# A change to a kernel

A Trainium2 kernel in Tile. Each change is traced through the code before it is run; then its result is given, and at the end why.

## The inputs

From the reference program:

~~~python
D_MODEL = 2048
BATCH = 1
SEQ = 256
DEPTH = 1
CHUNK = 64
QUERY_BLOCK = 128
SB_HEADS = 8
SB_HEAD_DIM = 128
MLA_HEADS = 8
MLA_NOPE_DIM = 128
MLA_ROPE_DIM = 64
MLA_V_DIM = 128
MLA_Q_RANK = 768
MLA_KV_RANK = 512
N_BRANCHES = 2
D_FF = -(-8 * D_MODEL // (3 * 256)) * 256
ROPE_THETA = 10000.0
NORM_EPS = 1e-6
NEG_INF = -1e30
SB_WIDTH = SB_HEADS * SB_HEAD_DIM
MLA_QK_DIM = MLA_NOPE_DIM + MLA_ROPE_DIM
IN_WIDTHS = [SB_WIDTH, SB_WIDTH, SB_WIDTH, MLA_Q_RANK, MLA_KV_RANK, MLA_ROPE_DIM, N_BRANCHES * D_MODEL]
D_IN = int(sum(IN_WIDTHS))
IN_OFFSETS = [int(o) for o in np.cumsum(IN_WIDTHS)[:-1]]
DA_HEADS = 4
DA_HD = 64
DA_W = DA_HEADS * 2 * DA_HD
SW_HEADS = 8
SW_KV = 2
SW_HD = 64
WINDOW = 128
SW_QW = SW_HEADS * SW_HD
SW_KW = SW_KV * SW_HD
MB_HEADS = 8
MB_HD = 64
MB_W = MB_HEADS * MB_HD
MB_BLOCK = 256
MB_TOPK = 3
MB_CHUNK = 32
Q_BLOCK = 128
N_BUCKETS = 32
MAX_DIST = 128
N_ATT_HEADS = DA_HEADS + SW_HEADS + MB_HEADS
N_BRANCH = 3
D_FF_2 = 5632
CONV_W = 3
def setup_inputs(seed=0):
    out = dict(first_inputs(seed))
    for name, value in second_inputs(seed + 1).items():
        if name != "x":
            out[name + "_2"] = value
    return out
def setup_inputs(seed=0):
    import zlib
    import numpy as np
    out = dict(_drawn_inputs(seed))
    spreads = {}
    factors = {'lam_q1_2': 153.881,
     'lam_k1_2': 2.769,
     'diff_subln_g_2': 18.718,
     'sinks_2': 44.238,
     'pre_mix_g_2': 3.103,
     'post_mix_g_2': 5.252,
     'pre_ffn_g_2': 4.31,
     'post_ffn_g_2': 68.028,
     'conv_b_2': 4.388,
     'lam_q2_2': 8.0,
     'lam_k2_2': 7.381}
    for name, (base, spread) in spreads.items():
        noise = np.random.default_rng([zlib.crc32(name.encode()), seed]).standard_normal(out[name].shape)
        drawn = base * np.exp(spread * noise) if base else spread * noise
        out[name] = __import__('jax').numpy.asarray(drawn.astype(out[name].dtype))
    for name, factor in factors.items():
        out[name] = (out[name] * factor).astype(out[name].dtype)
    return out
~~~

## The kernel

This version passes the check below. Parts that the changes do not touch are left out, as marked.

~~~python
import math
from contextlib import ExitStack
import numpy as np
import concourse.bass as bass
import concourse.bacc as bacc
import concourse.tile as tile
from concourse import mybir
from concourse.bass_utils import run_bass_kernel_spmd
F32 = mybir.dt.float32
F32R = mybir.dt.float32r
BF16 = mybir.dt.bfloat16
I32 = mybir.dt.int32
AF = mybir.ActivationFunctionType
OP = mybir.AluOpType
PSUM = bass.MemoryType.PSUM
P = 128
T = 256
NT = T // P
D = 2048
KD = D // P
FF = 5632
KF = FF // P
EPS = 1e-6
BIG = 1e30
LAM_INIT = 0.8 - 0.6 * math.exp(-0.3 * 0)
MAGIC = 1.5 * 2.0**23
def _two_pi():
    parts, rest = [], 2 * math.pi
    for i in range(4):
        step = 2.0 ** (-9 - 12 * i)
        c = math.floor(rest / step) * step
        parts.append(c)
        rest -= c
    return parts
TWO_PI = _two_pi()
G_BUFS = 64
PIECE = 1024
LOOK_DMA = 7
LOOK_SPLIT = 3
class Groups:
    def __init__(self):
        self.names, self.arrays, self.sizes = {}, {}, {}
    def add(self, key, w, col_groups):
        flat, where, off = [], [], 0
        k = w.shape[0] // P
        w3 = w.reshape(k, P, w.shape[1])
        for cols in col_groups:
            width = sum(b - a for a, b in cols)
            offs = []
            pk = PIECE // width
            for k0 in range(0, k, pk):
                kn = min(pk, k - k0)
                part = np.concatenate([w3[k0 : k0 + kn, :, a:b] for a, b in cols], axis=2)
                flat.append(np.ascontiguousarray(part.transpose(1, 0, 2)).reshape(-1))
                offs.append((off, k0, kn))
                off += P * kn * width
            where.append((width, offs))
        self.arrays["w_" + key] = np.concatenate(flat)
        self.sizes[key] = where
def heads(a, n, step, width, off=0):
    return [(a + i * step + off, a + i * step + off + width) for i in range(n)]
def span(a, n, w=512):
    return [[(a + i * w, a + (i + 1) * w)] for i in range(n)]
def column(v):
    return np.ascontiguousarray(v.reshape(-1, P).T)
def lay_out(x):
    g = Groups()
    w1 = x["w_in"][0]
    g.add(
        "in1",
        w1,
        [[(3072, 3584)], [(3584, 3840), (4352, 4416)], [(3840, 4352)]]
        + span(2048, 2) + span(0, 4, 256) + span(1024, 4, 256) + span(4416, 16, 256),
    )
    uq = [heads(384 * i, 2, 192, 128) for i in range(4)] + [heads(0, 8, 192, 64, 128)]
    g.add("uq", x["w_uq"][0], uq)
    ukv = [heads(h * 256, 2, 256, 128) for h in (0, 2, 4, 6)] + [heads(h * 256, 4, 256, 128, 128) for h in (0, 4)]
    g.add("ukv", x["w_ukv"][0], ukv)
    g.add("osb", x["w_o_sb"][0], span(0, 8, 256))
    g.add("omla", x["w_o_mla"][0], span(0, 8, 256))
    g.add("out1", x["w_out"][0], span(0, 4))
    both = [[(i * P, i * P + P), (FF + i * P, FF + i * P + P)] for i in range(KF)]
    g.add("gu", x["w_gate_up"][0], both)
    g.add("dn1", x["w_down"][0], span(0, 4))
    w2 = x["w_in_2"][0]
    swq = [[(1536 + h * 64, 1536 + h * 64 + 64) for i in ii for h in (i, 4 + i)] for ii in ((0, 1), (2, 3))]
    g.add(
        "in2",
        w2,
        span(0, 4, 256) + span(1024, 1) + swq + [[(2048, 2304)]]
        + span(2304, 4, 256) + span(3328, 1) + span(3840, 24, 256),
# ... lines 92 to 120 left out
    )
    a["lams"] = np.ascontiguousarray(
        np.concatenate([x["lam_q1_2"][0], x["lam_k1_2"][0], x["lam_q2_2"][0], x["lam_k2_2"][0], x["sinks_2"][0]])
    ).reshape(1, -1)
# ... lines 125 to 129 left out
def consts(a):
# ... lines 131 to 139 left out
    a["c_freq"] = np.tile(inv_freq(half)[None, :], (P, 1))
# ... lines 141 to 148 left out
def inv_freq(half):
    bits = FREQ_BITS
    assert len(bits) == half
    return np.array(bits, np.uint32).view(np.float32)
FREQ_BITS = [
# ... lines 154 to 158 left out
BUCKET_EDGES = [
# ... lines 160 to 162 left out
def rel_bucket(d):
    return np.searchsorted(np.array(BUCKET_EDGES), d, side="right") - 1
class Group:
    def __init__(self, key, idx, act, evac, kind="w", pre=None, hook=None, after=None):
        self.key, self.idx, self.act, self.evac = key, idx, act, evac
        self.kind, self.pre, self.hook, self.after = kind, pre, hook, after
        self.twin = self.of = self.ps = self.started = None
class Net:
    def __init__(self, ctx, tc, dram, sizes, colpos, out):
        self.tc, self.nc = tc, tc.nc
        self.dram, self.sizes, self.colpos, self.out = dram, sizes, colpos, out
        pool = lambda name, bufs, **k: ctx.enter_context(tc.tile_pool(name=name, bufs=bufs, **k))
# ... lines 175 to 177 left out
        self.mpool = pool("m", 4)
        self.gpool = pool("g", G_BUFS)
        self.pm = pool("pm", 4, space=PSUM)
        self.pa = pool("pa", 4, space=PSUM)
# ... lines 182 to 186 left out
    def name(self, s):
        self.n += 1
        return f"{s}_{self.n}"
    def g(self, s="g", dt=F32, shape=(P, 512)):
        return self.gpool.tile(list(shape), dt, tag="g", name=self.name(s))
    def pair(self, s):
        t = self.g(s, F32R)
        return t[:, 0:T], t[:, T : 2 * T], t
    def aux(self, s="aux"):
        return self.pa.tile([P, 512], F32, tag="aux", name=self.name(s))
    def small(self, w=2, s="st"):
        t = self.spool.tile([P, 16], F32, tag="st", name=self.name(s))
        return t[:, 0:w]
    def const(self, shape, s, dt=F32):
        return self.cpool.tile(list(shape), dt, name=s)
    def col(self, name, i):
        c = self.colpos[name] + i
        return self.colv[:, c : c + 1]
    def add_side(self, gens):
        self.queue.extend(gens)
    def step(self, width=2):
        while len(self.active) < width and self.queue:
            self.active.append(self.queue.pop(0))
        if self.active:
            gen = self.active.pop(0)
            try:
                next(gen)
                self.active.append(gen)
            except StopIteration:
                pass
    def drain_side(self):
        self.flush_tail()
        while self.active or self.queue:
            self.step()
    def add_tail(self, gen, after=None):
        self.tail.append((gen, after))
    def tail_step(self):
        old, self.tail = self.tail, []
        for gen, after in old:
            try:
                next(gen)
                self.tail.append((gen, after))
            except StopIteration:
                if after:
                    after()
    def flush_tail(self):
        while self.tail:
            self.tail_step()
    def load_piece(self, i):
# ... lines 236 to 244 left out
        raw = self.wpool.tile([P, PIECE], F32, tag="raw", name=self.name("raw"))
# ... lines 246 to 248 left out
    def load_x(self, j):
        for t in range(NT):
            c = slice(j * 512, (j + 1) * 512)
            self.nc.sync.dma_start(self.res[:, t, c], self.dram["x_nat"][:, t, c])
    def split_piece(self, i):
        raw, n, kn, width = self.raws.pop(i)
        hi = self.wpool.tile([P, PIECE], F32R, tag="hi", name=self.name("hi"))
        lo = self.wpool.tile([P, PIECE], F32R, tag="lo", name=self.name("lo"))
        self.nc.scalar.copy(hi[:, :n], raw[:, :n])
        self.nc.vector.tensor_tensor(lo[:, :n], raw[:, :n], hi[:, :n].bitcast(F32), op=OP.subtract)
        self.wts[i] = tuple(t[:, :n].rearrange("p (k c) -> p k c", k=kn) for t in (hi, lo)) + (width,)
    def load_ahead(self, i):
        while self.dma_at < min(len(self.order), i + LOOK_DMA + 1):
            self.load_piece(self.dma_at)
            self.dma_at += 1
    def split_ahead(self, i):
        while self.split_at < min(len(self.order), i + LOOK_SPLIT + 1):
            self.split_piece(self.split_at)
            self.split_at += 1
    def pieces(self, g):
        return len(self.sizes[g.key][g.idx][1])
    def run(self, groups):
# ... lines 271 to 280 left out
        slot = 0
        for i, (g, kp) in enumerate(self.order):
            self.load_ahead(i)
            if kp == 0:
                if g.pre:
                    g.pre()
                g.ps = [self.pm.tile([P, 512], F32, tag="mm", name=self.name("mm")) for _ in range(2)]
# ... lines 288 to 294 left out
                slot += 1
            if last:
                gen = g.evac(g.ps)
                if gen is not None:
                    self.add_tail(gen, g.after)
                elif g.after:
                    g.after()
            self.tail_step()
            self.step()
    def hook_of(self, g):
        return g.hook or (g.of.hook if g.of else None)
    def multiply(self, g, kp, wt, last):
        hi, lo, width = wt
        kn, ps = hi.shape[1], g.ps
        k0 = self.sizes[g.key][g.idx][1][kp][1]
        for kk in range(kn):
            xh, xl, both = g.act(k0 + kk)
            end = last and kk == kn - 1
            jobs = []
            nw = {"w": width // P, "a": 0, "m": 1}[g.kind]
            for n in range(nw):
                cs = slice(n * P, (n + 1) * P)
                jobs.append((n * 512, 2 * T, hi[:, kk, cs], both, False))
                jobs.append((n * 512 + T, T, lo[:, kk, cs], xh, end))
            cn = width - nw * P
            if cn:
                for t in range(NT):
                    ts = slice(t * P, (t + 1) * P)
                    o = t * 512 if g.kind == "a" else 512 + t * cn
                    for w, x in ((hi, xh), (lo, xh), (hi, xl)):
                        jobs.append((o, cn, x[:, ts], w[:, kk, nw * P :], end and x is xl))
            for o, on, lhs, rhs, stop in jobs:
                start = o // 512 not in g.started
                g.started.add(o // 512)
                self.nc.tensor.matmul(
                    ps[o // 512][:, o % 512 : o % 512 + on], lhsT=lhs, rhs=rhs, start=start, stop=stop, skip_group_check=True
                )
class Blocks(Net):
    def setup(self):
        nc, d = self.nc, self.dram
        self.cmat = self.const([P, 768], "cmat")
        self.colv = self.const([P, d["colv"].shape[1]], "colv")
        self.ident = self.cmat[:, 0:128]
        self.low = self.cmat[:, 128:256]
        self.neg1 = self.cmat[:, 256:384]
        self.mla_mask = self.cmat[:, 512:768]
        self.ident_bf = self.const([P, P], "ident_bf", BF16)
        self.strict_bf = self.const([P, P], "strict_bf", BF16)
        self.mhalf = self.const([P, 2], "mhalf")
        self.ones = self.const([P, 1], "ones")
        self.res = self.const([P, NT, D], "res")
        self.rbc = self.const([P, T], "rbc")
        self.rbq = self.const([P, T], "rbq")
        self.sums = self.const([P, NT, 4], "sums")
        self.pos = self.const([P, NT], "pos", I32)
        self.lams = self.const([P, 264], "lams")
        self.freq = self.g("freq")[:, 0:32]
        nc.scalar.preload_act_table_set("trig_and_small")
        nc.sync.dma_start(self.ident, d["c_mat"][:, 0:128])
        nc.scalar.dma_start(self.colv[:, 0:KD], d["colv"][:, 0:KD])
        nc.gpsimd.dma_start(self.pos, d["pos"])
        nc.gpsimd.dma_start(self.freq, d["c_freq"])
        nc.gpsimd.dma_start(self.lams, d["lams"][0:1, :].partition_broadcast(P))
        nc.vector.memset(self.mhalf, -0.5)
        nc.vector.memset(self.ones, 1.0)
    def cast_masks(self):
        self.nc.vector.tensor_copy(self.ident_bf, self.ident)
        self.nc.vector.tensor_copy(self.strict_bf, self.cmat[:, 384:512])
    def rstd(self, ss, n, w=NT):
        y, r = self.small(w), self.small(w, "r")
        self.nc.vector.tensor_scalar(y, ss, 1.0 / n, EPS, op0=OP.mult, op1=OP.add)
        self.nc.gpsimd.tensor_tensor(r, y, self.mhalf[:, 0:w], op=OP.pow)
        return r
    def sum_sq(self, src, acc):
        junk = self.g("junk")
        self.nc.scalar.activation(junk[:, 0 : src.shape[-1]], src, AF.Square, accum_out=acc)
    def stats(self, j):
        for t in range(NT):
            self.sum_sq(self.res[:, t, j * 512 : (j + 1) * 512], self.sums[:, t, j : j + 1])
    def total(self, n):
        ss = self.small()
        self.nc.vector.tensor_reduce(ss, self.sums, axis=mybir.AxisListType.X, op=OP.add)
        return self.rstd(ss, n)
    def diagonal(self, r):
        diag = self.mpool.tile([P, T], F32, tag="m", name=self.name("dg"))
        for t in range(NT):
            self.nc.vector.tensor_scalar(
                diag[:, t * P : (t + 1) * P], self.ident, r[:, t : t + 1], -1.0, op0=OP.mult, op1=OP.mult
            )
        return diag
    def broadcast_r(self, diag, qscale):
        nc = self.nc
        ps = self.aux("rb")
        nc.tensor.matmul(ps[:, 0:T], lhsT=self.neg1, rhs=diag, start=True, stop=True)
        nc.scalar.copy(self.rbc, ps[:, 0:T])
        if qscale is not None:
            nc.vector.tensor_scalar(self.rbq, ps[:, 0:T], qscale, None, op0=OP.mult)
    def split_act(self, dst, src, scale=None):
        nc = self.nc
        hi, lo = dst[0:2]
        if scale is None:
            nc.scalar.copy(hi, src)
            nc.vector.tensor_tensor(lo, src, hi.bitcast(F32), op=OP.subtract)
        else:
            nc.scalar.activation(hi, src, AF.Copy, scale=scale)
            nc.vector.scalar_tensor_tensor(lo, src, scale, hi.bitcast(F32), op0=OP.mult, op1=OP.subtract)
    def normed_tile(self, k, gname):
        ps = self.aux("tr")
        for t in range(NT):
            self.nc.tensor.transpose(ps[:, t * P : (t + 1) * P], self.res[:, t, k * P : (k + 1) * P], self.ident)
        u = self.pair("u")
        self.split_act(u, ps[:, 0:T], self.col(gname, k))
        return u
    def load_rows(self, i):
        self.gain = [self.g("gain") for _ in range(4)]
        for j in range(4):
            src = self.dram["rows"][i : i + 1, j * 512 : (j + 1) * 512].partition_broadcast(P)
            self.nc.gpsimd.dma_start(self.gain[j], src)
    def post_evac(self, j):
        def f(ps):
            tiles = [self.g("mg") for _ in range(NT)]
            for t in range(NT):
                self.sum_sq(ps[t], self.sums[:, t, j : j + 1])
                v = 1 - t
                self.nc.vector.tensor_tensor(tiles[v], ps[v], self.gain[j], op=OP.mult)
            self.gain[j] = None
            self.mg[j] = tiles
        return f
    def residual(self, j, r, t, half=None, dve=True):
        h = self.res[:, t, j * 512 : (j + 1) * 512]
        m = self.mg[j][t]
        if half is not None:
            h, m = (x[:, half * 256 : half * 256 + 256] for x in (h, m))
        if dve:
            self.nc.vector.scalar_tensor_tensor(h, m, r[:, t : t + 1], h, op0=OP.mult, op1=OP.add)
        else:
            self.nc.scalar.activation(m, m, AF.Copy, scale=r[:, t : t + 1])
            self.nc.gpsimd.tensor_tensor(h, h, m, op=OP.add)
    def renorm(self, first, gname, qscale, update=True, twin=None):
        self.u = [None] * KD
        if twin:
            first.twin, twin.of = twin, first
        units = {0: 1, 1: 2, 3: 3} if twin else {0: 1, 2: 2, 4: 3}
        sums = {1: 0, 3: 1, 4: 2, 5: 3}
        def unit(q):
            if update and q == 0:
                for half in range(2):
                    for t in range(NT):
                        self.residual(q, self.rpost, t, half)
            for k in range(4 * q, 4 * q + 4):
                self.u[k] = self.normed_tile(k, gname)
        def pre():
            self.r_ready = False
            if update:
                self.rpost = self.total(D)
            unit(0)
            ready(1)
        def ready(q):
            if update and q < 4:
                self.residual(q, self.rpost, 1, dve=False)
                self.residual(q, self.rpost, 0)
        def late():
            for q in range(4):
                self.stats(q)
                yield
            self.rpre = self.total(D)
            yield from broadcast()
        def broadcast():
            diag = self.diagonal(self.rpre)
            yield
            self.broadcast_r(diag, qscale)
            self.r_ready = True
        def hook(p):
            if p in units:
                unit(units[p])
                ready(units[p] + 1)
            if p == 5 and twin:
                self.add_tail(late())
            if not twin:
                if p in sums:
                    self.stats(sums[p])
                if p == 6:
                    self.rpre = self.total(D)
                if p == 7:
                    self.add_tail(broadcast())
        first.pre, first.hook = pre, hook
    def put_o(self, ps, name, scale=None):
        o = self.pair(name)
        self.split_act(o, ps[:, 0:T], scale)
        return o
    def stick_head(self, h):
        nc = self.nc
        q, k = self.sq[h], self.sk[h]
        v = [self.sv[h // 4][t][:, (h % 4) * P : (h % 4) * P + P] for t in range(NT)]
        z = self.aux("z")
        nc.tensor.matmul(z[:, 0:T], lhsT=k[:, 0:P], rhs=q, start=True, stop=False, skip_group_check=True)
        nc.tensor.matmul(z[:, T:384], lhsT=k[:, P:T], rhs=q[:, P:T], start=False, stop=False, skip_group_check=True)
        for c in (0, T):
            nc.tensor.matmul(z[:, c : c + P], lhsT=self.ident_bf, rhs=self.strict_bf, start=False, stop=False, skip_group_check=True)
        zz = z[:, 0:384]
        a = self.g("a")[:, 0:384]
        nc.scalar.activation(a, zz, AF.Abs)
        nc.scalar.activation(a, a, AF.Exp, scale=-1.0)
        nc.scalar.activation(a, a, AF.Ln, bias=self.ones)
        sp = self.g("sp")[:, 0:384]
        nc.vector.scalar_tensor_tensor(sp, zz, 0.0, a, op0=OP.max, op1=OP.add)
        yield
        nc.tensor.matmul(zz, lhsT=self.low, rhs=sp, start=False, stop=False, skip_group_check=True)
        nc.tensor.matmul(z[:, P:T], lhsT=self.neg1, rhs=sp[:, T:384], start=False, stop=True, skip_group_check=True)
        w = self.g("w")[:, 0:384]
        nc.scalar.activation(w, zz, AF.Exp)
        yield
        self.o_sb[h] = self.put_o(self.weigh(v, w), "osb")
    def weigh(self, v, w, ps=None, rows=slice(0, P)):
        nc = self.nc
        ps = self.aux("o") if ps is None else ps
        nc.tensor.matmul(ps[rows, 0:T], lhsT=v[0], rhs=w[:, 0:T], start=True, stop=False, skip_group_check=True)
        nc.tensor.matmul(ps[rows, P:T], lhsT=v[1], rhs=w[:, T:384], start=False, stop=True, skip_group_check=True)
        return ps
    def scores(self, parts, mask, floor=None):
        nc = self.nc
        s = self.aux("s")
        for c, w, qs, start in ((0, T, slice(P, T), True), (T, P, slice(0, P), False)):
            for i, (q, k) in enumerate(parts):
                nc.tensor.matmul(
                    s[:, c : c + w], lhsT=q[:, qs], rhs=k[:, 0:w], start=start and i == 0,
                    stop=i == len(parts) - 1, skip_group_check=True,
                )
        e = self.g("e")
        mn = self.small()
        for i, (c, w) in enumerate(((0, T), (T, P))):
# ... lines 526 to 528 left out
            )
        if floor is not None:
            nc.vector.tensor_scalar(mn, mn, floor, None, op0=OP.min)
        sm = self.small()
# ... lines 533 to 537 left out
    def divide(self, e, c):
        for i, (a, w) in enumerate(((0, T), (T, P))):
            self.nc.vector.tensor_scalar(e[:, a : a + w], e[:, a : a + w], c[:, i : i + 1], None, op0=OP.mult)
    def turn(self, e):
        nc = self.nc
        ps = self.aux("pt")
        for dst, src in ((0, 2), (1, 0), (2, 1)):
            nc.tensor.transpose(ps[:, dst * P : (dst + 1) * P], e[:, src * P : (src + 1) * P], self.ident)
        pt = self.g("pt")[:, 0:384]
        nc.vector.tensor_copy(pt, ps[:, 0:384])
        return pt
    def inverse(self, sm):
        c = self.small()
        self.nc.vector.reciprocal(c, sm)
        return c
    def mla_head(self, h):
        b = slice(64 * (h % 2), 64 * (h % 2) + 64)
        parts = [(self.mq[h], self.mk[h]), (self.mqr[h // 2][b], self.kr[b])]
        e, _, sm = self.scores(parts, self.mla_mask)
        self.divide(e, self.inverse(sm))
        yield
        w = self.turn(e)
        yield
        v = [self.mv[h // 4][t][:, (h % 4) * P : (h % 4) * P + P] for t in range(NT)]
        self.o_mla[h] = self.put_o(self.weigh(v, w), "omla")
    def bias_tile(self, h):
        m = self.mpool.tile([P, T], F32, tag="m", name=self.name("m"))
        src = bass.AP(self.bias.tensor, self.bias.offset + h * P * 384 + 127, [[383, P], [1, T]])
        self.nc.gpsimd.dma_start(m, src)
        return m
    def diff_head(self, h):
# ... lines 569 to 589 left out
        v = [self.dv[t][:, h * P : (h + 1) * P] for t in range(NT)]
        ps = self.aux("on")
        for j, (lhs, val, start) in enumerate(((w[:, 0:P], v[0], True), (w[:, P:T], v[0], False), (w[:, T:384], v[1], False))):
            c = P * min(j, 1)
            nc.tensor.matmul(ps[:, c : c + P], lhsT=lhs, rhs=val, start=start, stop=j != 1, skip_group_check=True)
        ss = self.small()
        for t in range(NT):
            self.sum_sq(ps[:, t * P : (t + 1) * P], ss[:, t : t + 1])
        r = self.rstd(ss, P)
        on = self.g("on")
        for t in range(NT):
            nc.vector.tensor_scalar(on[:, t * P : (t + 1) * P], ps[:, t * P : (t + 1) * P], r[:, t : t + 1], None, op0=OP.mult)
        yield
        po = self.aux("ot")
        for t in range(NT):
            nc.tensor.transpose(po[:, t * P : (t + 1) * P], on[:, t * P : (t + 1) * P], self.ident)
        self.o_a[h] = self.put_o(po, "oa", self.subg)
    def soft_pair(self, qs, ks, masks, vs, out, i, name, floors=None, sinks=None):
# ... lines 608 to 622 left out
        for j in range(2):
            ws.append(self.turn(es[j]))
            yield
        ps = self.aux("o")
        for j in range(2):
            self.weigh(vs[j], ws[j], ps, slice(64 * j, 64 * j + 64))
        out[i] = self.put_o(ps, name)
    def evac_rows(self, store, i, scale=None):
        def f(ps):
            tiles = []
            for t in range(NT):
                o = self.g("nat")
                if scale is None:
                    self.nc.scalar.copy(o, ps[t])
                else:
                    self.nc.scalar.activation(o, ps[t], AF.Copy, scale=self.rpre[:, t : t + 1])
                tiles.append(o)
            store[i] = tiles
        return f
    def gather(self, ps, name, scale=None, n=2):
        nc = self.nc
        low, o = self.g("low"), self.g(name)
        for i in range(n):
            c = slice(i * T, (i + 1) * T)
            a, b = ps[i][:, 0:T], ps[i][:, T : 2 * T]
            if scale is None:
                nc.scalar.copy(low[:, c], b)
                nc.vector.tensor_tensor(o[:, c], a, low[:, c], op=OP.add)
            else:
                nc.scalar.mul(low[:, c], b, scale)
                nc.vector.scalar_tensor_tensor(o[:, c], a, scale, low[:, c], op0=OP.mult, op1=OP.add)
        return o
    def scale_r(self, o, rb, n=2):
        o3 = o[:, 0 : n * T].rearrange("p (n t) -> p n t", n=n)
        self.nc.gpsimd.tensor_tensor(o3, o3, rb[:, None, :].to_broadcast([P, n, T]), op=OP.mult)
    def gathered(self, ps, name, rb, n=2):
        o = self.gather(ps, name, n=n)
        yield
        while not self.r_ready:
            yield
        self.scale_r(o, rb, n)
        return o
    def evac_cols(self, store, i, mult):
        def f(ps):
            if mult is None or isinstance(mult, float):
                o = self.gather(ps, "tr", mult)
            else:
                o = yield from self.gathered(ps, "tr", mult)
            for n in range(2):
                store[2 * i + n] = o[:, n * T : (n + 1) * T]
            store["pair", i] = o
        return f
    def rope_tables(self):
        nc = self.nc
        posf = self.const([P, NT], "posf")
        for _ in range(10):
            yield
        nc.vector.tensor_copy(posf, self.pos)
        self.cast_masks()
        self.trig = self.const([P, 2, NT * 32], "trig")
        r, n, nh = (self.g("rp")[:, 0 : NT * 32] for _ in range(3))
        for t in range(NT):
            nc.vector.tensor_scalar(r[:, t * 32 : (t + 1) * 32], self.freq, posf[:, t : t + 1], None, op0=OP.mult)
        def rounded(dst, src, scale):
            nc.vector.tensor_scalar(dst, src, scale, MAGIC, op0=OP.mult, op1=OP.add)
            nc.vector.tensor_scalar(dst, dst, MAGIC, None, op0=OP.subtract)
        def take(m, c):
            nc.vector.scalar_tensor_tensor(r, m, -c, r, op0=OP.mult, op1=OP.add)
        rounded(n, r, 1.0 / (2 * math.pi))
        rounded(nh, n, 1.0 / 2048)
        nc.vector.scalar_tensor_tensor(n, nh, -2048.0, n, op0=OP.mult, op1=OP.add)
        for c in TWO_PI:
            take(nh, 2048.0 * c)
            take(n, c)
        rounded(n, r, 1.0 / (2 * math.pi))
        for c in TWO_PI[:3]:
            take(n, c)
        lim = 3.1415925
        nc.vector.tensor_scalar(r, r, -lim, lim, op0=OP.max, op1=OP.min)
        a = self.g("rp")[:, 0 : NT * 32]
        half = self.const([P, 1], "halfpi")
        nc.vector.memset(half, math.pi / 2)
        nc.scalar.activation(self.trig[:, 0], r, AF.Sin)
        nc.scalar.activation(a, r, AF.Abs)
        nc.scalar.activation(self.trig[:, 1], a, AF.Sin, bias=half, scale=-1.0)
    def rotate(self, dst, src, t, n):
        nc = self.nc
        a, b = (self.g("ro")[:, 0 : n * 64].rearrange("p (h x j) -> p h x j", h=n, x=2) for _ in range(2))
        for o, which in ((a, 1), (b, 0)):
            f = self.trig[:, which, t * 32 : (t + 1) * 32][:, None, None, :].to_broadcast([P, n, 2, 32])
            nc.vector.tensor_tensor(o, src, f, op=OP.mult)
        nc.vector.tensor_tensor(dst[:, :, 0], a[:, :, 0], b[:, :, 1], op=OP.subtract)
        nc.vector.tensor_tensor(dst[:, :, 1], a[:, :, 1], b[:, :, 0], op=OP.add)
    def latents(self):
        nc = self.nc
        qa, qb, kv = self.lat["qa"], self.lat["qb"], self.lat["kv"]
        ss = self.small(2 * NT + NT)
        for t in range(NT):
            self.sum_sq(qa[t], ss[:, t : t + 1])
            self.sum_sq(qb[t][:, 0:256], ss[:, NT + t : NT + t + 1])
            self.sum_sq(kv[t], ss[:, 2 * NT + t : 2 * NT + t + 1])
        nc.vector.tensor_tensor(ss[:, 0:NT], ss[:, 0:NT], ss[:, NT : 2 * NT], op=OP.add)
        rq, rk = self.rstd(ss[:, 0:NT], 768), self.rstd(ss[:, 2 * NT :], 512)
        kr = self.g("kr")
        for t in range(NT):
            for src, r in ((qa[t], rq), (qb[t][:, 0:256], rq), (kv[t], rk)):
                nc.vector.tensor_scalar(src, src, r[:, t : t + 1], None, op0=OP.mult)
            for c in range(2):
                dst = kr[:, t * P + 64 * c : t * P + 64 * c + 64].rearrange("p (h x j) -> p h x j", h=1, x=2)
                self.rotate(dst, qb[t][:, 256:320].rearrange("p (h x j) -> p h x j", h=1, x=2), t, 1)
        for _ in range(4):
            yield
        cols = [(qa, c, "qn", c) for c in range(4)] + [(qb, c, "qn", 4 + c) for c in range(2)]
        cols += [(kv, c, "kvn", c) for c in range(4)]
        self.ql, self.kl = [], []
        for i, (src, c, gname, k) in enumerate(cols):
            ps = self.aux("lt")
            for t in range(NT):
                nc.tensor.transpose(ps[:, t * P : (t + 1) * P], src[t][:, c * P : (c + 1) * P], self.ident)
            u = self.pair("lat")
            self.split_act(u, ps[:, 0:T], self.col(gname, k))
            (self.ql if gname == "qn" else self.kl).append(u)
            if i % 2:
                yield
        ps = self.aux("lt")
        for t in range(NT):
            nc.tensor.transpose(ps[:, t * P : (t + 1) * P], kr[:, t * P : (t + 1) * P], self.ident)
        self.kr = self.const([P, T], "krt")
        nc.scalar.copy(self.kr, ps[:, 0:T])
    def evac_qb(self, ps):
        tiles = []
        for t in range(NT):
            o = self.g("qb")
            self.nc.scalar.activation(o[:, 0:320], ps[t][:, 0:320], AF.Copy, scale=self.rpre[:, t : t + 1])
            tiles.append(o)
        self.lat["qb"] = tiles
    def evac_qrope(self, ps):
        self.qrot = []
        for t in range(NT):
            o = self.g("qrot")
            form = lambda x: x.rearrange("p (h x j) -> p h x j", h=8, x=2)
            self.rotate(form(o), form(ps[t]), t, 8)
            self.qrot.append(o)
    def turn_qrope(self):
        for i in range(4):
            if i % 2 == 0:
                o = self.g("qrt")
                ps = self.aux("qt")
            c = (i % 2) * T
            for t in range(NT):
                self.nc.tensor.transpose(ps[:, c + t * P : c + (t + 1) * P], self.qrot[t][:, i * P : (i + 1) * P], self.ident)
            self.mqr[i] = o[:, c : c + T]
            if i % 2:
                self.nc.scalar.mul(o, ps, -(192.0 ** -0.5))
                yield
    def split_pair(self, src, store, i):
        hi, lo = self.g("hh", F32R), self.g("hl", F32R)
        self.split_act((hi, lo), src)
        for n in range(2):
            c = slice(n * T, (n + 1) * T)
            store[2 * i + n] = (hi[:, c], lo[:, c], None)
    def sigmoids(self, gates, bname, n):
        for p in range(n):
            while ("pair", p) not in gates:
                yield
            for i in (2 * p, 2 * p + 1):
                self.nc.scalar.activation(gates[i], gates[i], AF.Sigmoid, bias=self.col(bname, i))
            if p % 2:
                yield
    def branch_evac(self, b, j, nb, gates):
        nc = self.nc
        def evac(ps):
# ... lines 795 to 797 left out
            yield
            nc.gpsimd.tensor_tensor(g, g, y, op=OP.mult)
            if not b:
                return
            yield
            nc.gpsimd.tensor_tensor(g, g, gates["pair", p - 8], op=OP.add)
            if b < nb - 1:
                return
# ... lines 806 to 808 left out
    def swiglu_evac(self, i):
        nc = self.nc
        def f(ps):
            o = yield from self.gathered(ps, "gu", self.rbc)
            yield
            g, u = o[:, 0:T], o[:, T : 2 * T]
            nc.scalar.activation(g, g, AF.Silu)
            yield
            nc.gpsimd.tensor_tensor(g, g, u, op=OP.mult)
            yield
            self.h[i] = self.pair("h")
            self.split_act(self.h[i], g)
        return f
    def conv_evac(self, i):
        nc = self.nc
        def f(ps):
# ... lines 825 to 838 left out
            nc.scalar.activation(g, g, AF.Gelu_apprx_tanh)
            yield
            nc.gpsimd.tensor_tensor(g, g, v, op=OP.mult)
            yield
            self.h[i] = self.pair("h")
            self.split_act(self.h[i], g)
        return f
    def ffn(self, key_up, key_dn, evac, gname, row):
        self.h = [None] * KF
        ups = [Group(key_up, i, lambda k: self.u[k], evac(i)) for i in range(KF)]
        self.renorm(ups[0], gname, None, twin=ups[1])
        dns = [Group(key_dn, j, lambda k: self.h[k], self.post_evac(j), "a") for j in range(4)]
        dns[0].pre = lambda: self.load_rows(row)
        return ups + dns
    def mix_out(self, branches, gates, key_out, row):
        self.mix = [None] * KD
        gs = []
        for j in range(8):
            for b, (key, o) in enumerate(branches):
                gs.append(Group(key, j, lambda k, o=o: o[k], self.branch_evac(b, j, len(branches), gates)))
        outs = [Group(key_out, j, lambda k: self.mix[k], self.post_evac(j), "a") for j in range(4)]
        outs[0].pre = lambda: self.load_rows(row)
        return gs, outs
    def block1(self):
        nc = self.nc
        u = lambda k: self.u[k]
        self.lat, self.sv, self.mv = {}, {}, {}
        self.sq, self.sk, self.mq, self.mk, self.mqr = {}, {}, {}, {}, {}
        gates = {}
        self.o_sb, self.o_mla = [None] * 8, [None] * 8
        gs = [
            Group("in1", 0, u, self.evac_rows(self.lat, "qa", 1), "a"),
            Group("in1", 1, u, self.evac_qb, "a"),
            Group("in1", 2, u, self.evac_rows(self.lat, "kv", 1), "a", after=lambda: self.add_side([self.latents()])),
        ]
        self.renorm(gs[0], "pre1", P ** -0.5, update=False)
        gs += [Group("in1", 3 + i, u, self.evac_rows(self.sv, i, 1), "a") for i in range(2)]
        gs += [Group("in1", 5 + i, u, self.evac_cols(self.sq, i, self.rbq)) for i in range(4)]
        gs += [Group("in1", 9 + i, u, self.evac_cols(self.sk, i, self.rbc)) for i in range(4)]
        def stick():
            self.drain_side()
            nc.scalar.preload_act_table_set("natural_log_exp_and_others")
            self.add_side([self.stick_head(h) for h in range(8)])
        ql, kl = (lambda k: self.ql[k]), (lambda k: self.kl[k])
        gs += [Group("uq", i, ql, self.evac_cols(self.mq, i, -(192.0 ** -0.5))) for i in range(4)]
        gs[-4].pre = stick
        gs += [Group("uq", 4, ql, self.evac_qrope, "a", after=lambda: self.add_side([self.turn_qrope()]))]
        gs += [Group("ukv", i, kl, self.evac_cols(self.mk, i, None)) for i in range(4)]
        gs += [Group("ukv", 4 + i, kl, self.evac_rows(self.mv, i), "a") for i in range(2)]
        heads = [self.mla_head(h) for h in range(8)]
        gs[-1].after = lambda: self.add_side(heads + [self.sigmoids(gates, "bg1", 16)])
        gs += [Group("in1", 13 + i, u, self.evac_cols(gates, i, self.rbc)) for i in range(16)]
        mixes, outs = self.mix_out([("osb", self.o_sb), ("omla", self.o_mla)], gates, "out1", 0)
        mixes[0].pre = self.drain_side
        ffn = self.ffn("gu", "dn1", self.swiglu_evac, "ffn1", 1)
        ffn[1].after = lambda: self.add_side([self.bias_rows()])
        return gs + mixes + outs + ffn
    def bias_rows(self):
        nc, d = self.nc, self.dram
        tab, hot, mask = self.g("tab"), self.g("hot"), self.g("bm")
        nc.gpsimd.dma_start(tab[:, 0:P], d["tab"])
        nc.gpsimd.dma_start(hot[:, 0:384], d["c_hot"])
        nc.gpsimd.dma_start(mask[:, 0:384], d["c_bmask"])
        yield
        yield
        ps = self.aux("bias")
        nc.tensor.matmul(ps[:, 0:384], lhsT=tab[:, 0:P], rhs=hot[:, 0:384], start=True, stop=True)
        nc.vector.tensor_tensor(mask[:, 0:384], ps[:, 0:384], mask[:, 0:384], op=OP.add)
        self.bias = self.tc.dram_tile([20, P, 384], F32, name="bias")
        nc.gpsimd.dma_start(self.bias, mask[0:20, None, 0:384].to_broadcast([20, P, 384]))
    def scalars(self):
        nc = self.nc
        lams = self.lams
        s = self.const([P, 4], "lam")
        junk = self.g("junk")
        for i in range(2):
            nc.vector.scalar_tensor_tensor(
                junk[:, 0:64], lams[:, i * 128 : i * 128 + 64], 1.0, lams[:, i * 128 + 64 : i * 128 + 128],
                op0=OP.mult, op1=OP.mult, accum_out=s[:, i : i + 1],
            )
        nc.scalar.activation(s[:, 0:2], s[:, 0:2], AF.Exp)
        nc.vector.tensor_tensor(s[:, 2:3], s[:, 1:2], s[:, 0:1], op=OP.subtract)
        nc.vector.tensor_scalar(s[:, 2:3], s[:, 2:3], LAM_INIT, None, op0=OP.subtract)
        nc.vector.tensor_scalar(s[:, 3:4], self.col("sub", 0), 1.0 - LAM_INIT, None, op0=OP.mult)
        self.nlam, self.subg = s[:, 2:3], s[:, 3:4]
        self.sinks = self.const([P, 2, 8], "sinks")
        nc.vector.tensor_copy(self.sinks[:, 0], lams[:, 256:264])
        nc.vector.tensor_scalar(self.sinks[:, 1], lams[:, 256:264], -1.0, None, op0=OP.mult)
    def evac_sw(self, ps):
        o = self.g("sv")
        for t in range(NT):
            self.nc.scalar.activation(
                o[:, t * P : (t + 1) * P], ps[1][:, t * P : (t + 1) * P], AF.Copy, scale=self.rpre[:, t : t + 1]
            )
        self.swv = [o[:, t * P : (t + 1) * P] for t in range(NT)]
        k = yield from self.gathered(ps, "sk", self.rbc, n=1)
        self.swk = k[:, 0:T]
    def block2(self):
        nc = self.nc
        u = lambda k: self.u[k]
        dq, dk, dv, bq, bk, bv, sq = {}, {}, {}, {}, {}, {}, {}
        self.o_a, self.o_b, self.o_c = [None] * 4, [None] * 4, [None] * 4
        gates = {}
        def diffs():
            self.dq, self.dk, self.dv = dq, dk, dv[0]
            self.scalars()
            self.add_side([self.diff_head(h) for h in range(4)])
        def windows():
            gens = []
            for i in range(4):
                vs = [[self.swv[t][:, 64 * j : 64 * j + 64] for t in range(NT)] for j in range(2)]
                hs = (i, 4 + i)
                gens.append(
                    self.soft_pair(
                        sq[i], self.swk, [4 + h for h in hs], vs, self.o_b, i, "ob",
                        floors=[self.sinks[:, 1, h : h + 1] for h in hs], sinks=[self.sinks[:, 0, h : h + 1] for h in hs],
                    )
                )
            self.add_side(gens)
        def mobas():
            gens = []
            for i in range(4):
                hs = (2 * i, 2 * i + 1)
                vs = [[bv[0][t][:, 64 * h : 64 * h + 64] for t in range(NT)] for h in hs]
                gens.append(self.soft_pair(bq[i], bk[i], [12 + h for h in hs], vs, self.o_c, i, "oc"))
            self.add_side(gens + [self.sigmoids(gates, "bg2", 24)])
        gs = [
            Group("in2", 0, u, self.evac_cols(dq, 0, self.rbq)),
            Group("in2", 1, u, self.evac_cols(dq, 1, self.rbq)),
            Group("in2", 2, u, self.evac_cols(dk, 0, self.rbc)),
            Group("in2", 3, u, self.evac_cols(dk, 1, self.rbc)),
            Group("in2", 4, u, self.evac_rows(dv, 0, 1), "a", after=diffs),
            Group("in2", 5, u, self.evac_cols(sq, 0, self.rbq)),
            Group("in2", 6, u, self.evac_cols(sq, 1, self.rbq)),
            Group("in2", 7, u, self.evac_sw, "m", after=windows),
            Group("in2", 8, u, self.evac_cols(bq, 0, self.rbq)),
            Group("in2", 9, u, self.evac_cols(bq, 1, self.rbq)),
            Group("in2", 10, u, self.evac_cols(bk, 0, self.rbc)),
            Group("in2", 11, u, self.evac_cols(bk, 1, self.rbc)),
            Group("in2", 12, u, self.evac_rows(bv, 0, 1), "a", after=mobas),
        ]
        self.renorm(gs[0], "pre2", -0.125, twin=gs[1])
        gs += [Group("in2", 13 + i, u, self.evac_cols(gates, i, self.rbc)) for i in range(24)]
        mixes, outs = self.mix_out([("oa", self.o_a), ("ob", self.o_b), ("oc", self.o_c)], gates, "out2", 2)
        mixes[0].pre = self.drain_side
        return gs + mixes + outs + self.ffn("up", "dn2", self.conv_evac, "ffn2", 3)
    def finish(self):
        r = self.total(D)
        for j in range(4):
            for t in range(NT):
                self.residual(j, r, t, dve=t == 0 or j == 3)
                c = slice(j * 512, (j + 1) * 512)
                self.nc.sync.dma_start(self.out[t * P : (t + 1) * P, c], self.res[:, t, c])
    def build(self):
        self.setup()
        self.add_side([self.rope_tables()])
        groups = self.block1() + self.block2()
        groups[-1].after = self.finish
        self.run(groups)
def kernel(**inputs):
    arrays, sizes, colpos = lay_out({k: np.asarray(v) for k, v in inputs.items()})
    nc = bacc.Bacc("TRN2", target_bir_lowering=False, num_devices=1)
    dram = {
        n: nc.dram_tensor(n, a.shape, mybir.dt.from_np(a.dtype), kind="ExternalInput").ap() for n, a in arrays.items()
    }
    out = nc.dram_tensor("out", (T, D), F32, kind="ExternalOutput").ap()
    with tile.TileContext(nc) as tc, ExitStack() as ctx:
        ctx.enter_context(tc.manual_schedule())
        Blocks(ctx, tc, dram, sizes, colpos, out).build()
    r = run_bass_kernel_spmd(nc, [arrays], core_ids=[0])
    return r.results[0]["out"].reshape(1, T, D)
~~~

## The check

Each version is built for the chip and then run in the instruction-level simulator with its race detector on. The run must end, and the outputs must be finite and agree with the reference within bounds. A version can fail by a data race, a semaphore race, a deadlock, NaN or inf, wrong values, a read of memory that it has not written, or a refusal by the build. The simulator fills memory that was never written with NaN and refuses most reads of bytes that still belong to an earlier tile. Tile gives a tile its slot at its first write; tiles of one tag take their slots in the order in which the code first writes them, while other ready work may be reordered; a deadlock over slots is found when the kernel is built.

## Change 1, to the kernel above

~~~diff
--- before.py
+++ after.py
@@ -33,7 +33,7 @@
         rest -= c
     return parts
 TWO_PI = _two_pi()
-G_BUFS = 64
+G_BUFS = 56
 PIECE = 1024
 LOOK_DMA = 7
 LOOK_SPLIT = 3
@@ -347,19 +347,25 @@
         self.rbq = self.const([P, T], "rbq")
         self.sums = self.const([P, NT, 4], "sums")
         self.pos = self.const([P, NT], "pos", I32)
-        self.lams = self.const([P, 264], "lams")
         self.freq = self.g("freq")[:, 0:32]
         nc.scalar.preload_act_table_set("trig_and_small")
         nc.sync.dma_start(self.ident, d["c_mat"][:, 0:128])
         nc.scalar.dma_start(self.colv[:, 0:KD], d["colv"][:, 0:KD])
         nc.gpsimd.dma_start(self.pos, d["pos"])
         nc.gpsimd.dma_start(self.freq, d["c_freq"])
-        nc.gpsimd.dma_start(self.lams, d["lams"][0:1, :].partition_broadcast(P))
         nc.vector.memset(self.mhalf, -0.5)
         nc.vector.memset(self.ones, 1.0)
+        self.idle = self.const([P, P], "idle", BF16)
+        nc.vector.memset(self.idle, 0.0)
+        self.warm(8)
     def cast_masks(self):
         self.nc.vector.tensor_copy(self.ident_bf, self.ident)
         self.nc.vector.tensor_copy(self.strict_bf, self.cmat[:, 384:512])
+    def warm(self, n):
+        ps = self.aux("warm")
+        rhs = self.idle[:, None, :].to_broadcast([P, 4, P])
+        for _ in range(n):
+            self.nc.tensor.matmul(ps.rearrange("p (a b) -> p a b", a=4), lhsT=self.idle, rhs=rhs, start=True, stop=True)
     def rstd(self, ss, n, w=NT):
         y, r = self.small(w), self.small(w, "r")
         self.nc.vector.tensor_scalar(y, ss, 1.0 / n, EPS, op0=OP.mult, op1=OP.add)
@@ -446,8 +452,11 @@
         def pre():
             self.r_ready = False
             if update:
+                self.warm(12)
                 self.rpost = self.total(D)
             unit(0)
+            if not update:
+                self.warm(4)
             ready(1)
         def ready(q):
             if update and q < 4:
@@ -688,12 +697,16 @@
             nc.vector.tensor_scalar(dst, dst, MAGIC, None, op0=OP.subtract)
         def take(m, c):
             nc.vector.scalar_tensor_tensor(r, m, -c, r, op0=OP.mult, op1=OP.add)
+        yield
         rounded(n, r, 1.0 / (2 * math.pi))
         rounded(nh, n, 1.0 / 2048)
         nc.vector.scalar_tensor_tensor(n, nh, -2048.0, n, op0=OP.mult, op1=OP.add)
         for c in TWO_PI:
             take(nh, 2048.0 * c)
             take(n, c)
+            if c == TWO_PI[1]:
+                yield
+        yield
         rounded(n, r, 1.0 / (2 * math.pi))
         for c in TWO_PI[:3]:
             take(n, c)
@@ -720,17 +733,21 @@
         for t in range(NT):
             self.sum_sq(qa[t], ss[:, t : t + 1])
             self.sum_sq(qb[t][:, 0:256], ss[:, NT + t : NT + t + 1])
+        yield
+        for t in range(NT):
             self.sum_sq(kv[t], ss[:, 2 * NT + t : 2 * NT + t + 1])
         nc.vector.tensor_tensor(ss[:, 0:NT], ss[:, 0:NT], ss[:, NT : 2 * NT], op=OP.add)
         rq, rk = self.rstd(ss[:, 0:NT], 768), self.rstd(ss[:, 2 * NT :], 512)
         kr = self.g("kr")
         for t in range(NT):
+            yield
             for src, r in ((qa[t], rq), (qb[t][:, 0:256], rq), (kv[t], rk)):
                 nc.vector.tensor_scalar(src, src, r[:, t : t + 1], None, op0=OP.mult)
+            yield
             for c in range(2):
                 dst = kr[:, t * P + 64 * c : t * P + 64 * c + 64].rearrange("p (h x j) -> p h x j", h=1, x=2)
                 self.rotate(dst, qb[t][:, 256:320].rearrange("p (h x j) -> p h x j", h=1, x=2), t, 1)
-        for _ in range(4):
+        for _ in range(2):
             yield
         cols = [(qa, c, "qn", c) for c in range(4)] + [(qb, c, "qn", 4 + c) for c in range(2)]
         cols += [(kv, c, "kvn", c) for c in range(4)]
@@ -891,11 +908,13 @@
         mixes, outs = self.mix_out([("osb", self.o_sb), ("omla", self.o_mla)], gates, "out1", 0)
         mixes[0].pre = self.drain_side
         ffn = self.ffn("gu", "dn1", self.swiglu_evac, "ffn1", 1)
-        ffn[1].after = lambda: self.add_side([self.bias_rows()])
+        ffn[-2].after = lambda: self.add_side([self.bias_rows()])
         return gs + mixes + outs + ffn
     def bias_rows(self):
         nc, d = self.nc, self.dram
         tab, hot, mask = self.g("tab"), self.g("hot"), self.g("bm")
+        self.lams = self.g("lams")[:, 0:264]
+        nc.gpsimd.dma_start(self.lams, d["lams"][0:1, :].partition_broadcast(P))
         nc.gpsimd.dma_start(tab[:, 0:P], d["tab"])
         nc.gpsimd.dma_start(hot[:, 0:384], d["c_hot"])
         nc.gpsimd.dma_start(mask[:, 0:384], d["c_bmask"])
~~~

### Trace

1. The diff, hunk by hunk.
   - `G_BUFS` goes from 64 to 56: eight fewer slots for tag "g", each [P, 512] in 4-byte elements.
   - `setup`: the const `lams` and its DMA go. The const `idle` ([P, P] BF16) with a memset, and `warm(8)`, are added.
   - `warm(n)` is new: one "aux" PSUM tile and n matmuls into it.
   - `renorm.pre`: `warm(12)` when updating, `warm(4)` otherwise.
   - `rope_tables`: three more yields.
   - `latents`: more yields, and the later wait drops from 4 to 2.
   - `block1`: `bias_rows` moves from `ffn[1].after` to `ffn[-2].after`.
   - `bias_rows`: `lams` becomes a "g" tile, loaded there.

2. `G_BUFS`, FFN 1. Does any phase hold more than 56 "g" tiles? `pair` takes one "g" tile for a hi/lo pair. `normed_tile` makes `u = self.pair("u")` for each of KD = 16 tiles, so u holds 16 slots. `swiglu_evac` makes `self.h[i] = self.pair("h")` for each of KF = 5632/128 = 44, so h grows to 44 slots.

3. When does u come free? Each up group has `lambda k: self.u[k]`, and `multiply` calls `g.act(k0 + kk)` for k = 0..15. Width is 256, so pk = 1024/256 = 4 and every group has 4 pieces. Group 43 reads u[12..15] in its last piece, so all late u tiles, and u[0] up to group 43 piece 0, have readers that late. When does h come free? Down group j = 3 reads `self.h[k]` for all 44, so no h tile is released during the ups.

4. The evacuation schedule, by hand. Group i's generator starts at its last piece and takes `low` and `o` in `gather`. The following four `tail_step` calls do `scale_r`, Silu, the product, and then the write of h[i]. With 4 pieces per group, h[i] is, past the first two groups, written at the last piece of group i+1.
   - First trip: h[0] not before the end of group 1; live is 16 + 1 plus temporaries. While `r_ready` is false this can only come later.
   - Middle: h[20] at the end of group 21; live is 16 + 21 + its `o` = 38.
   - h[39] at the end of group 40: 16 u + h[0..38] = 39 + `o` of group 39 = 56, before h[39] itself, which would be the 57th.
   - Under the old 64: before h[42], live is 16 + 42 + `o` = 59; h[42] makes 60, and `low` and `o` of group 43 at most 62. This agrees with the passing code and its constant.

5. Can h[39] get a slot another way? The `o` of group 39 cannot go first, because `split_act(self.h[i], g)` reads g while writing h[39]. No u tile can go, because groups 41..43 read each of them. No h tile can go before the down groups. Temporaries already past their last reader do not help: 56 slots are held by tiles with readers still to come.

6. Could the work of groups 41..43 run ahead of the blocked write and free u? The write of h[39] is `nc.scalar.copy(hi, src)` on ScalarE. Every weight piece needs `self.nc.scalar.copy(hi[:, :n], raw[:, :n])` on the same engine, and `LOOK_SPLIT = 3` puts only three pieces beyond the current one ahead. Group 40's last piece plus three reaches at most group 41 piece 2. Groups 42 and 43 need splits that `split_piece` writes after the copy into h[39]. The Trainium skill's PSUM page calls ScalarE's queue strict FIFO, and `manual_schedule()` is entered here. So h[39] waits for a u release, the release waits for group 43's matmuls, those wait for hi splits, and the splits sit behind h[39]. Even if h[39] found a slot by reordering, h[40..42] add more tiles while group 43 still needs u. The cycle does not depend on timing. Part of `run` is left out, but liveness rests on the printed `multiply` and evacuations.

7. `warm`. Is it legal? `idle` is BF16 for both operands, is memset over all 128 columns before the first `warm`, and the output is 4 × 128 = 512 fp32, one 2 KiB bank. The moving operand has a zero step, which only re-reads. The tile is never read by others, so nothing consumes its zeros. Does it disturb accumulation? Its `start=True` clears bits only in its own bank, and a live tile never shares that bank. The next owner of the slot opens with `start=True` or a transpose. This closes.

8. `renorm.pre`. Could `warm(12)` lack an aux slot? Before mixes, `drain_side` has emptied the side queue, and the FFN and block 2 pres open with at most a finished `bias_rows`. One of four aux slots suffices. Closed.

9. `rope_tables` yields. Is `trig` still written before `rotate` in `latents`? Ten old yields plus one, one inside the loop at `TWO_PI[1]`, and one more make 13, so 14 steps finish it. Groups in1 0, 1, 2 have 8, 6 (width 320, pk 3) and 8 pieces, that is 22. `latents` is added at the 22nd, after 21 steps for rope. Closed by that count.

10. `latents` yields. `ss` gets its kv columns before the `rstd` on them, and `kr` is rotated before its transposes. `stick` runs `drain_side` before the uq groups, so `ql` and `kl` are complete. The early yields change no data order.

11. `bias_rows` and `lams`. `ffn[-2]` is down group 2, whose `post_evac` returns None, so `after` runs at once. Down group 3 has 44/2 = 22 pieces, against 3 steps needed. The only printed reader of `self.lams` is `scalars()`, called by `diffs` in block 2, after the DMA. The 264 columns fit in 512. Parts of `diff_head` are left out; it is taken to use `nlam`.

12. Weighing. The moves of `lams`, the yields and the warm matmuls all close. The slot count does not: 16 u tiles and up to 44 h tiles must coexist, 60 against 56 slots, and the release depends on work queued behind the blocked write. That is met on every schedule, when the slots are assigned at build. The forecast is a slot deadlock in the first FFN's up projection, before any value is computed.

Verdict before the run: it deadlocks (chance of passing: 3 in 100).

### Result

The version deadlocked.

~~~text
DeadlockException: Deadlock detected!
Tile gu_1881_10119 (needed by I-10121, InstTensorTensor from kernel.py::659) is waiting for a slot of tag 'g' of pool 'g' (bufs=56); all of that tag's slots are held by h_1259_6391, h_1260_6394, h_1267_6443, h_1284_6545, h_1301_6647, h_1318_6749, h_1335_6851, h_1352_6953, h_1369_7055, h_1386_7157, h_1403_7259, h_1420_7361, h_1437_7463, h_1454_7565, h_1471_7667, h_1488_7769, h_1505_7871, h_1522_7973, h_1539_8075, h_1556_8177, h_1573_8279, h_1590_8381, h_1607_8483, h_1624_8585, h_1641_8687, h_1658_8789, h_1675_8891, h_1692_8993, h_1709_9095, h_1726_9197, h_1743_9299, h_1760_9401, h_1777_9503, h_ [cut]
Tile raw_1882_10124 (needed by I-10125, InstDMACopy from kernel.py::247) is waiting for a slot of tag 'raw' of pool 'w' (bufs=4); all of that tag's slots are held by raw_1865_10022, raw_1870_10047, raw_1873_10070, raw_1876_10093.
If the tiles on a line above must be live at the same time, raise bufs= for their tag or give some of them another tag.
  line 1024, in kernel: with tile.TileContext(nc) as tc, ExitStack() as ctx:
~~~

## Trying a fix

Steps 4 to 6 found this: `G_BUFS = 56` is the fault. The message stops at gu_1881, group 39's `o`, slightly before h[39]: 16 u, h[0..38] and `low` fill 56 slots. Its holder list is cut. The repair restores 64.

~~~diff
--- before.py
+++ after.py
@@ -34,5 +34,5 @@
     return parts
 TWO_PI = _two_pi()
-G_BUFS = 56
+G_BUFS = 64
 PIECE = 1024
 LOOK_DMA = 7
~~~

By program-order liveness the first up projection needs at most 62 slots, so 64 close the cycle. Eight slots return 16 KiB per partition, yet `lams` gave up 1056 bytes and `idle` takes 256, so space stays below the passing kernel's. Down group 3 holds 44 h, one gain, eight merge tiles and four from `bias_rows`: 57 before junk. A fault hidden behind the build is the remaining risk. Chance of passing: 92 in 100.

The patched version passed the check.

The run confirms that 64 slots let the build finish and that the patched version passes the check; it was not run on a chip. The patch cures the fault and gives up only the eight-slot saving of the change. The warm matmuls, the new yields and the moved `lams` passed together, none tested alone. The forecast's 62 is an upper bound: in program order the ups hold at most 60. Its 57 for down group 3 is too high as well: that group's own two merge tiles are written after its last h reads, so 44 h, one gain, six merge tiles and the four of `bias_rows` make 55.

## Why change 1 failed

A tile waits while every slot of its tag is held, as the message states, so a phase must fit its live tiles when the work that frees one is queued behind the blocked write. Here that work, the matmuls of group 43, needs the VectorE subtraction in `split_piece`, which is behind the blocked add. In program order the demand rises to 16 + 42 + 2 = 60 at the end of group 42; the earlier `G_BUFS = 64` covered it.

On a chip. The build stops while the instructions are being ordered, so no program exists and nothing reaches a chip.

The trace in hindsight. The forecast was right. Steps 3 to 6 decided it: u and h must live together, and the splits that would free u sit behind the blocked write.

Steps 4 to 6 put the stop one write too late: "h[39] waits for a u release". The tile refused is `gu` of group 39, because step 4 left its `low` out of the 56; the instruction is a VectorE add, not the ScalarE copy.

Step 12 is false in "16 u tiles and up to 44 h tiles must coexist": h[42] and h[43] are written after group 43's last u read. Step 6 errs in the same way where it counts h[42] among the tiles added "while group 43 still needs u". For the same reason step 4's count of 16 u beside h[42], and its 62, is only an upper bound and not a forced demand.

The pass of the patched version settles the other hunks together for the check. Step 11's remark on `diff_head` leaned on left-out lines.

To carry over. When a change lowers `bufs` of a shared tag, count the tiles with readers still to come at each write of the longest phase, including both temporaries of an evacuation, and check whether the work that frees a slot is queued behind the write that needs it.
